# Hybrid transformer block: Fourier, latent attention and convolution branches, gated FFN

A Trainium2 kernel in Tile, and a series of changes to it. Each change is traced through the code, then its result is given.

The kernel computes adaptive-norm modulation, three gated mixing branches (a Fourier transform, latent attention over 512 tokens plus 256 context keys, and a 3-tap convolution), an output projection and a SiLU-gated FFN. Most matmul operands are split into a high and a low F32R part, and `mm3` accumulates three products per block in PSUM; ScalarE and VectorE do most of the splitting, and GpSimd takes some SBUF-only operations. Tiles come from pools, most of which open and close with a phase, and tiles sharing a tag rotate over a fixed number of slots, such as the 8 `yt` slots of `ypool`. In the attention phase the generator `prep(hp)` issues the projections and transposes of one head pair step by step, while `scores`, `transp` and `weigh` work on the pair before it. Semaphores are generated from the tile accesses, and through the first phase the SP queue keeps code order.

## The inputs

The reference program's inputs, by name, type and shape:

~~~text
x: float32 [1, 512, 2048]
c: float32 [1, 2048]
ctx: float32 [1, 256, 2048]
c_ctx: float32 [2048]
w_ada: float32 [1, 2048, 12288]
b_ada: float32 [1, 12288]
norm_mix: float32 [1, 2048]
norm_ffn: float32 [1, 2048]
w_in: float32 [1, 2048, 9024]
b_gate: float32 [1, 6144]
q_a_norm: float32 [1, 512]
kv_a_norm: float32 [1, 256]
w_uq: float32 [1, 512, 1536]
w_ukv: float32 [1, 256, 2048]
q_norm: float32 [1, 192]
k_norm: float32 [1, 192]
w_f_out: float32 [1, 512, 2048]
w_mla_out: float32 [1, 1024, 2048]
conv_w: float32 [1, 3, 512]
w_conv_out: float32 [1, 512, 2048]
w_out: float32 [1, 2048, 2048]
w_ffn_gate: float32 [1, 2048, 5632]
w_ffn_up: float32 [1, 2048, 5632]
w_ffn_down: float32 [1, 5632, 2048]
~~~

## The kernel

This version passes the check below.

~~~python
import math
from contextlib import ExitStack
import concourse.bass as bass
import concourse.tile as tile
from concourse import mybir
from concourse.masks import make_identity
from concourse._compat import with_exitstack
F32 = mybir.dt.float32
F32R = mybir.dt.float32r
BF16 = mybir.dt.bfloat16
AF = mybir.ActivationFunctionType
ALU = mybir.AluOpType
AX = mybir.AxisListType
PS = bass.MemoryType.PSUM
DR = bass.MemoryType.DRAM
P = 128
T = 512
D = 2048
KT = D // P
NCTX = 256
DFF = 5632
H = 8
NOPE = 128
ROPE = 64
KEYS = T + NCTX
OFF_CQ, OFF_CKV, OFF_CX, OFF_CB, OFF_CC, OFF_G = 512, 1024, 1344, 1856, 2368, 2880
EPS = 1e-6
@with_exitstack
def hybrid_block(ctx: ExitStack, tc: tile.TileContext, I, out):
    nc = tc.nc
    mul, add, sub = ALU.mult, ALU.add, ALU.subtract
    w_ada, w_in = I["w_ada"][0], I["w_in"][0]
    w_uq, w_ukv = I["w_uq"][0], I["w_ukv"][0]
    const = ctx.enter_context(tc.tile_pool(name="const", bufs=1))
    tmp = ctx.enter_context(tc.tile_pool(name="tmp", bufs=3))
    small = ctx.enter_context(tc.tile_pool(name="small", bufs=2))
    ypool = ctx.enter_context(tc.tile_pool(name="ypool", bufs=8))
    dram = ctx.enter_context(tc.tile_pool(name="dram", bufs=1, space=DR))
    def t2(name="t2"):
        return tmp.tile([P, 512], F32, tag="t2", name=name)
    def yt(name, dt):
        return ypool.tile([P, 2, 512], dt, tag="yt", name=name)
    def tk(t):
        return slice(t * P, (t + 1) * P)
    def split_load(src, a, n):
        raw = stage.tile([P, a, n], F32, tag="raw", name="raw")
        nc.sync.dma_start(raw, src)
        hi = stage.tile([P, a, n], F32R, tag="whi", name="whi")
        lo = stage.tile([P, a, n], F32R, tag="wlo", name="wlo")
        nc.scalar.copy(hi, raw)
        nc.vector.tensor_tensor(lo, raw, hi.bitcast(F32), op=sub)
        return hi, lo
    def wblk(w, k0, nk, c0, n):
        return split_load(w[k0 * P:(k0 + nk) * P, c0:c0 + n].rearrange("(k p) n -> p k n", p=P), nk, n)
    def mm3(ps, a, b, start, stop):
        nc.tensor.matmul(ps, a[0], b[0], start=start, stop=False)
        nc.tensor.matmul(ps, a[1], b[0], start=False, stop=False)
        nc.tensor.matmul(ps, a[0], b[1], start=False, stop=stop)
    def split_to(hi, lo, src):
        nc.scalar.copy(hi, src)
        nc.vector.tensor_tensor(lo, src, hi.bitcast(F32), op=sub)
    ident = const.tile([P, P], F32, name="ident")
    make_identity(nc, ident)
    ones = const.tile([P, P], F32, name="ones")
    nc.vector.memset(ones, 1.0)
    sel = const.tile([P, 2, P], F32R, name="sel")
    nc.gpsimd.memset(sel.bitcast(F32), 0.0)
    for i in range(2):
        nc.scalar.copy(sel[:, i, i:i + 1], ones[:, :1])
    mhalf = const.tile([P, 8], F32, name="mhalf")
    nc.vector.memset(mhalf, -0.5)
    cols = const.tile([P, P], F32, name="cols")
    cols2 = const.tile([P, P], F32, name="cols2")
    C_C, C_CC, C_NM, C_NF, C_BG, C_QA, C_KVA, C_QN, C_KN = 0, 16, 32, 48, 64, 112, 116, 118, 119
    C2_BA, C2_CW = 0, 96
    def rsq(dst, v):
        nc.gpsimd.tensor_tensor(dst, v, mhalf[:, :v.shape[-1]], op=ALU.pow)
    silc = const.tile([P, 32], F32, name="silc")
    modc = const.tile([P, 4, 16], F32, name="modc")
    a2 = const.tile([P, 16], F32, name="a2")
    AL = const.tile([P, KT, 2], F32, name="AL")
    SH = const.tile([P, KT, 2], F32, name="SH")
    gqk = const.tile([P, 1], F32, name="gqk")
    st_q = const.tile([P, 4], F32, name="st_q")
    rcq = const.tile([P, 4], F32, name="rcq")
    rcq2 = const.tile([P, 4], F32, name="rcq2")
    st_kv = const.tile([P, 6], F32, name="st_kv")
    rkv = const.tile([P, 6], F32, name="rkv")
    rkv2 = const.tile([P, 6], F32, name="rkv2")
    krss = const.tile([P, 6], F32, name="krss")
    krot = const.tile([P, 6, ROPE], F32, name="krot")
    spx = [dram.tile([P, 2, 512], F32, name=f"spx{i}") for i in range(8)]
    spa = [dram.tile([P, 512], F32, name=f"spa{i}") for i in range(KT)]
    spg = [dram.tile([P, 512], F32, name=f"spg{i}") for i in range(KT)]
    actx = ExitStack()
    actp = actx.enter_context(tc.tile_pool(name="act1", bufs=16, reuse_waits="tile"))
    stage = actx.enter_context(tc.tile_pool(name="stage1", bufs=3, reuse_waits="tile"))
    sx = ExitStack()
    spool = sx.enter_context(tc.tile_pool(name="spool", bufs=6, reuse_waits="tile"))
    rx = ExitStack()
    rawpool = rx.enter_context(tc.tile_pool(name="rawpool", bufs=5, side="right", reuse_waits="tile"))
    psx = ExitStack()
    psp = psx.enter_context(tc.tile_pool(name="ps0", bufs=5, space=PS, reuse_waits="tile"))
    def bank(tag, name, bufs):
        return psp.tile([P, 512], F32, tag=tag, name=name, bufs=bufs)
    def act(name, dt):
        return actp.tile([P, 2, 512], dt, tag="act", name=name)
    order = ExitStack()
    order.enter_context(tc.manual_schedule(engines={mybir.EngineType.SP}))
    xs = small.tile([P, 4, 2], F32, name="xs", bufs=1)
    xT = [yt(f"xT{i}", F32) for i in range(8)]
    def load_tok(src, nt, half, ss, poolf):
        r = []
        for t in range(nt):
            x = poolf()
            nc.sync.dma_start(x, src[t * P:(t + 1) * P, half * 1024:(half + 1) * 1024])
            r.append(x)
        tok_stats(r, half, ss)
        return r
    def tok_stats(r, half, ss):
        for t, x in enumerate(r):
            junk = tmp.tile([P, 1024], BF16, tag="junk", name="junk", bufs=1)
            nc.scalar.activation(junk, x, AF.Square, accum_out=ss[:, t, half:half + 1])
    xr_ = [load_tok(I["x"][0], 4, 0, xs, lambda: spool.tile([P, 1024], F32, tag="s", name="xtok")),
           load_tok(I["x"][0], 4, 1, xs, lambda: actp.tile([P, 1024], F32, tag="act", name="xtok"))]
    rows = t2("rows")
    rows2 = t2("rows2")
    def load_rows(dst, r0, ap, n):
        (nc.scalar if dst is rows else nc.gpsimd).dma_start(dst[r0:r0 + n, :P], ap)
    load_rows(rows, C_C, I["c"].rearrange("o (k p) -> (o k) p", p=P), 16)
    load_rows(rows, C_CC, I["c_ctx"].rearrange("(k p) -> k p", p=P), 16)
    load_rows(rows, C_NM, I["norm_mix"].rearrange("o (k p) -> (o k) p", p=P), 16)
    load_rows(rows, C_NF, I["norm_ffn"].rearrange("o (k p) -> (o k) p", p=P), 16)
    load_rows(rows, C_BG, I["b_gate"].rearrange("o (k p) -> (o k) p", p=P), 48)
    load_rows(rows, C_QA, I["q_a_norm"].rearrange("o (k p) -> (o k) p", p=P), 4)
    load_rows(rows, C_KVA, I["kv_a_norm"].rearrange("o (k p) -> (o k) p", p=P), 2)
    load_rows(rows, C_QN, I["q_norm"][:, :NOPE], 1)
    load_rows(rows, C_KN, I["k_norm"][:, :NOPE], 1)
    load_rows(rows2, C2_BA, I["b_ada"].rearrange("o (k p) -> (o k) p", p=P), 96)
    load_rows(rows2, C2_CW, I["conv_w"][0].rearrange("w (k p) -> (w k) p", p=P), 12)
    def x_tr(half):
        r = xr_[half]
        for k in range(8):
            kt = half * 8 + k
            pt = bank("tp", "ptx", 2)
            for t in range(4):
                nc.tensor.transpose(pt[:, t * P:(t + 1) * P], r[t][:, k * P:(k + 1) * P], ident)
            if half == 0 or k % 2 == 0:
                nc.vector.tensor_copy(xT[kt // 2][:, kt % 2], pt)
            else:
                nc.scalar.copy(xT[kt // 2][:, kt % 2], pt)
    x_tr(0)
    pt = bank("tp", "pt", 2)
    nc.tensor.transpose(pt[:, :120], rows[:120, :P], ident[:120, :120])
    nc.vector.tensor_copy(cols[:, :120], pt[:, :120])
    pt = bank("tp", "pt", 2)
    nc.tensor.transpose(pt[:, :108], rows2[:108, :P], ident[:108, :108])
    nc.vector.tensor_copy(cols2[:, :108], pt[:, :108])
    nc.scalar.activation(silc, cols[:, :32], AF.Silu)
    nc.vector.tensor_tensor(gqk, cols[:, C_QN:C_QN + 1], cols[:, C_KN:C_KN + 1], op=mul)
    cst = [actp.tile([P, 8, P], F32R, tag="act", name=f"cst{i}") for i in range(2)]
    for i in range(2):
        nc.gpsimd.memset(cst[i].bitcast(F32), 0.0)
        for l in range(2):
            s = silc[:, 16 * l + 8 * i:16 * l + 8 * i + 8]
            nc.scalar.copy(cst[i][:, :, 2 * l], s)
            nc.vector.tensor_tensor(cst[i][:, :, 2 * l + 1], s, cst[i][:, :, 2 * l].bitcast(F32), op=sub)
    x_tr(1)
    def bcast_rows(dst, rs, n):
        pt = bank("tp", "ptb", 2)
        for t in range(n):
            dg = small.tile([P, P], F32, tag="dg", name="dg", bufs=2)
            nc.vector.tensor_scalar(dg, ident, rs[:, t:t + 1], None, op0=mul)
            nc.tensor.matmul(pt[:, t * P:(t + 1) * P], ones, dg, start=True, stop=True)
        nc.vector.tensor_copy(dst, pt[:, :n * P])
    def row_rstd(ss, n, width):
        ms = small.tile([P, 8], F32, tag="ms", name="ms")
        nc.vector.tensor_tensor(ms[:, :n], ss[:, :, 0], ss[:, :, 1], op=add)
        nc.vector.tensor_scalar(ms[:, :n], ms[:, :n], 1.0 / width, EPS, op0=mul, op1=add)
        rs = small.tile([P, 8], F32, tag="rs", name="rs")
        rsq(rs[:, :n], ms[:, :n])
        return rs
    rbc = spool.tile([P, 512], F32, tag="rbc", name="rbc", bufs=1)
    bcast_rows(rbc, row_rstd(xs, 4, D), 4)
    hh = [None] * 8
    hl = [None] * 8
    hch = [None] * 4
    hcl = [None] * 4
    rbc_c = spool.tile([P, NCTX], F32, tag="rbcc", name="rbc_c", bufs=1)
    POOL_UNITS = (0, 2, 4)
    fps = [bank("ps", f"fps{t}", 5) for t in range(4)]
    fq = []
    def f_step(n=1):
        for _ in range(n):
            if fq:
                c, j, t, fw = fq.pop(0)
                mm3(fps[t], (hh[c][:, j, tk(t)], hl[c][:, j, tk(t)]), fw,
                    c == 0 and j == 0, c == 7 and j == 1)
    for c in range(8):
        gv = bank("gv", "gv", 1) if c % 2 else bank("ps", "gv", 5)
        late = []
        for k2 in range(8):
            if k2 % 2:
                raw = stage.tile([P, 2, 2, 256], F32, tag="raw", name="raws")
            else:
                raw = rawpool.tile([P, 2, 2, 256], F32, tag="raws", name="raws", bufs=4)
            for s in range(2):
                nc.sync.dma_start(raw[:, :, s], w_ada[k2 * 256:(k2 + 1) * 256, s * D + c * 256:s * D + (c + 1) * 256]
                                  .rearrange("(k p) n -> p k n", p=P))
            rf = raw.rearrange("p k s n -> p k (s n)")
            hi = stage.tile([P, 2, 512], F32R, tag="whi", name="whi")
            lo = stage.tile([P, 2, 512], F32R, tag="wlo", name="wlo")
            nc.scalar.copy(hi, rf)
            eng = nc.gpsimd if k2 in POOL_UNITS else nc.vector
            eng.tensor_tensor(lo, rf, hi.bitcast(F32), op=sub)
            for j in range(2):
                kt = 2 * k2 + j
                nc.tensor.matmul(gv, cst[kt // 8][:, kt % 8], hi[:, j], start=kt == 0, stop=False)
            late.append((k2, lo))
            f_step()
            if len(late) > 1 or k2 == 7:
                for u, lo in late:
                    for j in range(2):
                        kt = 2 * u + j
                        nc.tensor.matmul(gv, cst[kt // 8][:, kt % 8], lo[:, j], start=False, stop=kt == KT - 1)
                late = []
        g4 = t2("g4")
        nc.vector.tensor_copy(g4[:4], gv[:4])
        pt = bank("tp", "ptg", 2)
        for j in range(4):
            nc.tensor.transpose(pt[:, 4 * j:4 * j + 4], g4[:4, j * P:(j + 1) * P], ident[:4, :4])
        gs = small.tile([P, 4, 2, 2], F32, tag="gs", name="gs")
        nc.vector.tensor_copy(gs.rearrange("p a b c -> p (a b c)"), pt[:, :16])
        g2 = small.tile([P, 4, 2], F32, tag="g2", name="g2")
        nc.vector.tensor_tensor(g2, gs[:, :, :, 0], gs[:, :, :, 1], op=add)
        for l in range(2):
            nc.vector.tensor_tensor(SH[:, 2 * c:2 * c + 2, l], g2[:, 0:2, l],
                                    cols2[:, C2_BA + 2 * c:C2_BA + 2 * c + 2], op=add)
            nc.vector.tensor_tensor(g2[:, 2:4, l], g2[:, 2:4, l],
                                    cols2[:, C2_BA + 16 + 2 * c:C2_BA + 16 + 2 * c + 2], op=add)
            nc.vector.scalar_tensor_tensor(AL[:, 2 * c:2 * c + 2, l], g2[:, 2:4, l], 1.0,
                                           cols[:, C_NM + 2 * c:C_NM + 2 * c + 2], op0=add, op1=mul)
        hh[c] = act(f"hh{c}", F32R)
        hl[c] = act(f"hl{c}", F32R)
        for j in range(2):
            kt = 2 * c + j
            u = t2("u")
            nc.vector.scalar_tensor_tensor(u, xT[c][:, j], AL[:, kt, 0:1], rbc, op0=mul, op1=mul)
            nc.scalar.activation(hh[c][:, j], u, AF.Identity, bias=SH[:, kt, 0:1])
            nc.vector.scalar_tensor_tensor(hl[c][:, j], u, SH[:, kt, 0:1], hh[c][:, j].bitcast(F32), op0=add, op1=sub)
        rawf = stage.tile([P, 2, 512], F32, tag="raw", name="rawf")
        nc.sync.dma_start(rawf, w_in[2 * c * P:2 * (c + 1) * P, 0:512].rearrange("(k p) n -> p k n", p=P))
        for j in range(2):
            fhi = rawpool.tile([P, 512], F32R, tag="fhi", name="fhi", bufs=3)
            flo = rawpool.tile([P, 512], F32R, tag="flo", name="flo", bufs=3)
            split_to(fhi, flo, rawf[:, j])
            fq += [(c, j, t, (fhi, flo)) for t in range(4)]
    f_step(8)
    Fh = [spool.tile([P, 2, 512], F32R, tag="s", name=f"Fh{i}") for i in range(2)]
    Fl = [spool.tile([P, 2, 512], F32R, tag="s", name=f"Fl{i}") for i in range(2)]
    for t in range(4):
        split_to(Fh[t // 2][:, t % 2], Fl[t // 2][:, t % 2], fps[t])
    def hk(kt, sl=slice(None)):
        return hh[kt // 2][:, kt % 2, sl], hl[kt // 2][:, kt % 2, sl]
    mod_steps = []
    mod_acc = [None]
    def mod_step(b, kt):
        raw = stage.tile([P, 1024], F32, tag="raw", name="raw")
        nc.sync.dma_start(raw, w_ada[kt * P:(kt + 1) * P, 2 * D + b * 1024:2 * D + (b + 1) * 1024])
        if kt == 0:
            mod_acc[0] = apool.tile([P, 1024], F32, tag="macc", name="macc", bufs=1)
            nc.vector.tensor_scalar(mod_acc[0], raw, silc[:, 0:1], None, op0=mul)
        else:
            nc.vector.scalar_tensor_tensor(mod_acc[0], raw, silc[:, kt:kt + 1], mod_acc[0], op0=mul, op1=add)
        if kt == KT - 1:
            acc = mod_acc[0]
            pt = bank("tp", "ptm", 2)
            hi = stage.tile([P, 2, 512], F32R, tag="whi", name="mhi")
            lo = stage.tile([P, 2, 512], F32R, tag="wlo", name="mlo")
            split_to(hi, lo, acc.rearrange("p (a n) -> p a n", a=2))
            for i in range(2):
                nc.tensor.matmul(pt, sel[:, i], hi[:, i], start=i == 0, stop=False)
                nc.tensor.matmul(pt, sel[:, i], lo[:, i], start=False, stop=i == 1)
            r2 = t2("r2")
            nc.vector.tensor_copy(r2[:2], pt[:2])
            pc = bank("tp", "ptn", 2)
            for j in range(4):
                nc.tensor.transpose(pc[:, 2 * j:2 * j + 2], r2[:2, tk(j)], ident[:2, :2])
            m, k0 = b // 2, (b % 2) * 8
            nc.vector.tensor_tensor(modc[:, m, k0:k0 + 8].rearrange("p (i j) -> p j i", i=2),
                                    pc[:, :8].rearrange("p (j i) -> p j i", i=2),
                                    cols2[:, C2_BA + 32 + b * 8:C2_BA + 40 + b * 8].rearrange("p (i j) -> p j i", i=2), op=add)
    for b in range(8):
        for kt in range(KT):
            mod_steps.append((b, kt))
    def mods(n=1):
        for _ in range(n):
            if mod_steps:
                mod_step(*mod_steps.pop(0))
    rx.close()
    cqx = ExitStack()
    cqp = cqx.enter_context(tc.tile_pool(name="cqp", bufs=4, side="right", reuse_waits="tile"))
    cqr = [spool.tile([P, 2, 512], F32, tag="s", name=f"cqr{i}") for i in range(2)]
    ctok = [[None, None], [None, None]]
    cqps = [bank("ps", f"cqp{t}", 5) for t in range(4)]
    for k2 in range(8):
        w = wblk(w_in, 2 * k2, 2, OFF_CQ, 512)
        nc.sync.dma_start(spx[k2], xT[k2])
        if 2 <= k2 < 6:
            i, t = (k2 - 2) // 2, k2 % 2
            ctok[i][t] = ypool.tile([P, 1024], F32, tag="yt", name="ctok")
            nc.sync.dma_start(ctok[i][t], I["ctx"][0][tk(t), i * 1024:(i + 1) * 1024])
        for j in range(2):
            kt = 2 * k2 + j
            for t in range(4):
                mm3(cqps[t], hk(kt, tk(t)), (w[0][:, j], w[1][:, j]), kt == 0, kt == KT - 1)
    for t in range(4):
        junk = tmp.tile([P, 1024], BF16, tag="junk", name="junk", bufs=1)
        nc.scalar.activation(junk[:, :512], cqps[t], AF.Square, accum_out=st_q[:, t:t + 1])
        nc.vector.tensor_copy(cqr[t // 2][:, t % 2], cqps[t])
    nc.vector.tensor_scalar(st_q, st_q, 1.0 / 512, EPS, op0=mul, op1=add)
    rsq(rcq, st_q)
    nc.vector.scalar_tensor_tensor(rcq2, rcq, 1.0 / 192, rcq, op0=mul, op1=mul)
    cqT = [[cqp.tile([P, 512], F32R, tag="cq3", name=f"cqT{j}{s}", bufs=8) for s in range(2)] for j in range(4)]
    for j in range(4):
        g = cols[:, C_QA + j:C_QA + j + 1]
        pt = bank("tp", "ptq", 2)
        for t in range(4):
            nc.tensor.transpose(pt[:, tk(t)], cqr[t // 2][:, t % 2, j * P:(j + 1) * P], ident)
        nc.scalar.activation(cqT[j][0], pt, AF.Copy, scale=g)
        nc.vector.scalar_tensor_tensor(cqT[j][1], pt, g, cqT[j][0].bitcast(F32), op0=mul, op1=sub)
    order.close()
    cs = small.tile([P, 2, 2], F32, name="cs", bufs=1)
    for half in range(2):
        tok_stats(ctok[half], half, cs)
    bcast_rows(rbc_c, row_rstd(cs, 2, D), 2)
    for q in range(4):
        hch[q] = ypool.tile([P, 4, NCTX], F32R, tag="yt", name=f"hch{q}")
        hcl[q] = ypool.tile([P, 4, NCTX], F32R, tag="yt", name=f"hcl{q}")
        for j2 in range(2):
            pt = bank("tp", "ptc", 2)
            for j in range(2):
                for t in range(2):
                    k = (4 * q + 2 * j2 + j) % 8
                    nc.tensor.transpose(pt[:, j * 256 + t * P:j * 256 + (t + 1) * P], ctok[q // 2][t][:, tk(k)], ident)
            for j in range(2):
                kt = 4 * q + 2 * j2 + j
                hj = hch[q][:, 2 * j2 + j]
                u = t2("uc")
                nc.vector.scalar_tensor_tensor(u[:, :NCTX], pt[:, j * 256:j * 256 + 256], AL[:, kt, 1:2], rbc_c, op0=mul, op1=mul)
                nc.scalar.activation(hj, u[:, :NCTX], AF.Identity, bias=SH[:, kt, 1:2])
                nc.vector.scalar_tensor_tensor(hcl[q][:, 2 * j2 + j], u[:, :NCTX], SH[:, kt, 1:2], hj.bitcast(F32),
                                               op0=add, op1=sub)
    kvp = [bank("ps", f"kvp{t}", 5) for t in range(5)] + [bank("gv", "kvp5", 1)]
    for k2 in range(8):
        w = wblk(w_in, 2 * k2, 2, OFF_CKV, 320)
        for j in range(2):
            kt = 2 * k2 + j
            ww = (w[0][:, j], w[1][:, j])
            for t in range(6):
                lhs = hk(kt, tk(t)) if t < 4 else (hch[kt // 4][:, kt % 4, tk(t - 4)], hcl[kt // 4][:, kt % 4, tk(t - 4)])
                mm3(kvp[t][:, :320], lhs, ww, kt == 0, kt == KT - 1)
    kvr = [spool.tile([P, 3, 320], F32, tag="s", name=f"kvr{i}") for i in range(2)]
    for t in range(6):
        junk = tmp.tile([P, 1024], BF16, tag="junk", name="junk", bufs=1)
        nc.scalar.activation(junk[:, :256], kvp[t][:, :256], AF.Square, accum_out=st_kv[:, t:t + 1])
        nc.scalar.activation(junk[:, :64], kvp[t][:, 256:320], AF.Square, accum_out=krss[:, t:t + 1])
        nc.vector.tensor_copy(kvr[t // 3][:, t % 3], kvp[t][:, :320])
    psx.close()
    psx = ExitStack()
    psp = psx.enter_context(tc.tile_pool(name="ps1", bufs=6, space=PS, reuse_waits="tile"))
    gx = ExitStack()
    gpool = gx.enter_context(tc.tile_pool(name="gpool", bufs=8, side="right", reuse_waits="tile"))
    nc.vector.tensor_scalar(st_kv, st_kv, 1.0 / 256, EPS, op0=mul, op1=add)
    rsq(rkv, st_kv)
    nc.vector.scalar_tensor_tensor(rkv2, rkv, 1.0 / 192, rkv, op0=mul, op1=mul)
    nc.vector.tensor_scalar(krss, krss, 1.0 / 192, EPS, op0=mul, op1=add)
    def rope_tables(pool, gain, name):
        cs = t2("rcs")[:, :256].rearrange("p (t s f) -> p t s f", t=4, s=2)
        nc.sync.dma_start(cs, I["rope"].rearrange("(t p) (s f) -> p t s f", p=P, s=2))
        gb = const.tile([P, ROPE], F32, name="gb" + name)
        nc.sync.dma_start(gb, gain[0, NOPE:].partition_broadcast(P))
        C = pool.tile([P, 4, ROPE], F32, tag="C" + name, name="C" + name, bufs=1)
        S = pool.tile([P, 4, ROPE], F32, tag="S" + name, name="S" + name, bufs=1)
        g1 = gb[:, 0:32].unsqueeze(1).broadcast_to([P, 4, 32])
        g2 = gb[:, 32:64].unsqueeze(1).broadcast_to([P, 4, 32])
        nc.vector.tensor_tensor(C[:, :, :32], cs[:, :, 0], g1, op=mul)
        nc.vector.tensor_tensor(C[:, :, 32:], cs[:, :, 0], g2, op=mul)
        nc.vector.scalar_tensor_tensor(S[:, :, :32], cs[:, :, 1], -1.0, g2, op0=mul, op1=mul)
        nc.vector.tensor_tensor(S[:, :, 32:], cs[:, :, 1], g1, op=mul)
        return C, S, gb
    Ck, Sk, gk = rope_tables(gpool, I["k_norm"], "k")
    for t in range(6):
        kr = kvr[t // 3][:, t % 3, 256:320]
        if t < 4:
            a = small.tile([P, 2, ROPE], F32, tag="ra", name="ra")
            b = small.tile([P, 2, ROPE], F32, tag="rb", name="rb")
            nc.vector.tensor_tensor(a[:, 0], kr, Ck[:, t], op=mul)
            nc.vector.tensor_tensor(b[:, 0, :32], kr[:, 32:], Sk[:, t, :32], op=mul)
            nc.vector.tensor_tensor(b[:, 0, 32:], kr[:, :32], Sk[:, t, 32:], op=mul)
            nc.vector.tensor_tensor(krot[:, t], a[:, 0], b[:, 0], op=add)
        else:
            nc.vector.tensor_tensor(krot[:, t], kr, gk, op=mul)
    ckvT = [[cqp.tile([P, KEYS], F32R, tag="cq2", name=f"ckvT{j}{s}", bufs=4) for s in range(2)] for j in range(2)]
    for j in range(2):
        g = cols[:, C_KVA + j:C_KVA + j + 1]
        for (t0, nt) in ((0, 4), (4, 2)):
            pt = bank("tp", "ptk", 2)
            for t in range(t0, t0 + nt):
                nc.tensor.transpose(pt[:, tk(t - t0)], kvr[t // 3][:, t % 3, j * P:(j + 1) * P], ident)
            dst = slice(t0 * P, (t0 + nt) * P)
            nc.scalar.activation(ckvT[j][0][:, dst], pt[:, :nt * P], AF.Copy, scale=g)
            nc.vector.scalar_tensor_tensor(ckvT[j][1][:, dst], pt[:, :nt * P], g, ckvT[j][0][:, dst].bitcast(F32),
                                           op0=mul, op1=sub)
    TH = T // 2 + 2
    G = [ypool.tile([P, 2, 2, TH], F32R, tag="yt", name=f"G{g}") for g in range(4)]
    for tr in range(2):
        gp = [bank("ps", f"gp{g}", 6) for g in range(4)]
        for u in range(2):
            w = split_load(I["dft_t"][tr, u * 256:(u + 1) * 256].rearrange("(k p) n -> p k n", p=P), 2, TH)
            for j in range(2):
                t = 2 * u + j
                for g in range(4):
                    gsl = tk(g)
                    mm3(gp[g][:, :TH], (Fh[u][:, j, gsl], Fl[u][:, j, gsl]), (w[0][:, j], w[1][:, j]), t == 0, t == 3)
        for g in range(4):
            split_to(G[g][:, 0, tr], G[g][:, 1, tr], gp[g][:, :TH])
    dc = split_load(I["dft_c"].rearrange("s p n -> p s n"), 2, P)
    fTh = [yt(f"fTh{i}", F32R) for i in range(2)]
    fTl = [yt(f"fTl{i}", F32R) for i in range(2)]
    for g in range(4):
        pa = bank("ps", "pa", 6)
        pb = bank("ps", "pb", 6)
        mm3(pa[:, :TH], (dc[0][:, 0], dc[1][:, 0]), (G[g][:, 0, 0], G[g][:, 1, 0]), True, True)
        mm3(pb[:, :TH], (dc[0][:, 1], dc[1][:, 1]), (G[g][:, 0, 1], G[g][:, 1, 1]), True, True)
        sa = t2("sa")
        f = t2("f")
        nc.scalar.copy(sa[:, :257], pa[:, :257])
        nc.vector.tensor_tensor(f[:, :257], sa[:, :257], pb[:, :257], op=sub)
        nc.vector.tensor_tensor(f[:, 257:512], sa[:, 255:0:-1], pb[:, 255:0:-1], op=add)
        split_to(fTh[g // 2][:, g % 2], fTl[g // 2][:, g % 2], f)
    gx.close()
    sx.close()
    ax = ExitStack()
    apool = ax.enter_context(tc.tile_pool(name="apool", bufs=2, side="right", reuse_waits="tile"))
    def proj_pair(w, c0, nkt, rhs, name, side=0):
        pp = [bank("ps", name, 6) for _ in range(2)]
        for k0 in range(0, nkt, 4):
            ww = wblk(w, k0, 4, c0, 256)
            mods(side)
            for k in range(4):
                kt = k0 + k
                for n in range(2):
                    mm3(pp[n], (ww[0][:, k, tk(n)], ww[1][:, k, tk(n)]), rhs(kt), kt == 0, kt == nkt - 1)
        return pp
    vTh = [yt(f"vTh{i}", F32R) for i in range(2)]
    vTl = [yt(f"vTl{i}", F32R) for i in range(2)]
    for i in range(2):
        cc = proj_pair(w_in, OFF_CC + 256 * i, KT, hk, "pcc", 1)
        cx = proj_pair(w_in, OFF_CX + 256 * i, KT, hk, "pcx", 1)
        ys = []
        for n in range(2):
            ct = 2 * i + n
            wv = [cols2[:, C2_CW + 4 * k + ct:C2_CW + 4 * k + ct + 1] for k in range(3)]
            uu = apool.tile([P, 512], F32, tag="cu", name="cu", bufs=2)
            yy = apool.tile([P, 512], F32, tag="cy", name="cy", bufs=2)
            nc.scalar.copy(uu, cc[n])
            nc.vector.tensor_tensor(uu, uu, cx[n], op=mul)
            nc.scalar.activation(yy, uu, AF.Copy, scale=wv[1])
            nc.vector.scalar_tensor_tensor(yy[:, 1:], uu[:, :511], wv[0], yy[:, 1:], op0=mul, op1=add)
            nc.vector.scalar_tensor_tensor(yy[:, :511], uu[:, 1:], wv[2], yy[:, :511], op0=mul, op1=add)
            ys.append(yy)
        cb = proj_pair(w_in, OFF_CB + 256 * i, KT, hk, "pcb", 1)
        for n in range(2):
            nc.vector.tensor_tensor(ys[n], ys[n], cb[n], op=mul)
            split_to(vTh[i][:, n], vTl[i][:, n], ys[n])
    def fk(kt):
        return fTh[kt // 2][:, kt % 2], fTl[kt // 2][:, kt % 2]
    def vk(kt):
        return vTh[kt // 2][:, kt % 2], vTl[kt // 2][:, kt % 2]
    def gate(b, j, n, pp):
        s = apool.tile([P, 512], F32, tag="sg", name="sg", bufs=4)
        nc.scalar.activation(s, pp, AF.Sigmoid, bias=cols[:, C_BG + b * 16 + 2 * j + n:C_BG + b * 16 + 2 * j + n + 1])
        return s
    for j in range(8):
        c0 = 256 * j
        g0 = proj_pair(w_in, OFF_G + c0, KT, hk, "pg0", 1)
        s0 = [gate(0, j, n, g0[n]) for n in range(2)]
        yf = proj_pair(I["w_f_out"][0], c0, 4, fk, "pyf", 1)
        for n in range(2):
            nc.vector.tensor_tensor(s0[n], s0[n], yf[n], op=mul)
        g2_ = proj_pair(w_in, OFF_G + 2 * D + c0, KT, hk, "pg2", 1)
        s2 = [gate(2, j, n, g2_[n]) for n in range(2)]
        yc = proj_pair(I["w_conv_out"][0], c0, 4, vk, "pyc")
        for n in range(2):
            nc.vector.tensor_tensor(s2[n], s2[n], yc[n], op=mul)
            nc.gpsimd.tensor_tensor(s0[n], s0[n], s2[n], op=add)
            nc.sync.dma_start(spa[2 * j + n], s0[n])
        g1 = proj_pair(w_in, OFF_G + D + c0, KT, hk, "pg1", 1)
        for n in range(2):
            s1 = gate(1, j, n, g1[n])
            nc.sync.dma_start(spg[2 * j + n], s1)
    mods(200)
    ax.close()
    actx.close()
    psx.close()
    bx = ExitStack()
    bpool = bx.enter_context(tc.tile_pool(name="bpool", bufs=4, reuse_waits="tile"))
    stage = bx.enter_context(tc.tile_pool(name="stageb", bufs=2, reuse_waits="tile"))
    rpool = bx.enter_context(tc.tile_pool(name="rpool", bufs=2, side="right", reuse_waits="tile"))
    psx = ExitStack()
    psp = psx.enter_context(tc.tile_pool(name="ps2", bufs=2, space=PS, reuse_waits="tile"))
    Cq, Sq, _ = rope_tables(rpool, I["q_norm"], "q")
    heads = {}
    def prep(hp):
        kT = [bpool.tile([P, 3, KEYS], F32R, tag="kT", name=f"kT{s}") for s in range(2)]
        vv = [[bpool.tile([P, 3, 2, P], F32R, tag="vh", name=f"vh{u}"),
               ypool.tile([P, 3, 2, P], F32R, tag="yt", name=f"vl{u}")] for u in range(2)]
        qT = [bpool.tile([P, 3, 512], F32R, tag="qT", name=f"qT{s}") for s in range(2)]
        sq = small.tile([P, 4, 2], F32, tag="sq", name="sq")
        qsc = small.tile([P, 4, 2], F32, tag="qsc", name="qsc")
        heads[hp] = (qT, kT, vv, qsc, yt(f"at{hp}", F32))
        W = {}
        def kv_mm(t):
            if t == 0:
                W["kv"] = wblk(w_ukv, 0, 2, hp * 512, 512)
            kvw = W["kv"]
            ps = bank("mm", "kvps", 2)
            for kt in range(2):
                mm3(ps, (ckvT[kt][0][:, tk(t)], ckvT[kt][1][:, tk(t)]), (kvw[0][:, kt], kvw[1][:, kt]), kt == 0, kt == 1)
            p3 = ps.rearrange("p (h s d) -> p h s d", h=2, s=2)
            ss = small.tile([P, 2], F32, tag="kss", name="kss")
            junk = tmp.tile([P, 1024], BF16, tag="junk", name="junk", bufs=1)
            for h in range(2):
                nc.scalar.activation(junk[:, :P], p3[:, h, 0], AF.Square, accum_out=ss[:, h:h + 1])
            nc.vector.tensor_scalar(ss, ss, rkv2[:, t:t + 1], krss[:, t:t + 1], op0=mul, op1=add)
            rk = small.tile([P, 2], F32, tag="rk", name="rk")
            rsq(rk, ss)
            vh, vl = vv[t // 3][0][:, t % 3], vv[t // 3][1][:, t % 3]
            nc.scalar.activation(vh, p3[:, :, 1], AF.Copy, scale=rkv[:, t:t + 1])
            nc.vector.scalar_tensor_tensor(vl, p3[:, :, 1], rkv[:, t:t + 1], vh.bitcast(F32), op0=mul, op1=sub)
            kn = small.tile([P, 2], F32, tag="kn", name="kn")
            nc.vector.tensor_scalar(kn, rk, rkv[:, t:t + 1], None, op0=mul)
            ks = t2("ks")
            for h in range(2):
                nc.scalar.activation(ks[:, tk(h)], p3[:, h, 0], AF.Copy, scale=kn[:, h:h + 1])
                nc.vector.tensor_scalar(ks[:, 256 + 64 * h:320 + 64 * h], krot[:, t], rk[:, h:h + 1], None, op0=mul)
            return ks
        def kv_tr(t, ks):
            pt = bank("tp", "ptk", 2)
            for i in range(3):
                nc.tensor.transpose(pt[:, tk(i)], ks[:, tk(i)], ident)
            pn = pt[:, :256].rearrange("p (a b) -> p a b", a=2)
            kh, kl = kT[0][:, :2, tk(t)], kT[1][:, :2, tk(t)]
            nc.scalar.activation(kh, pn, AF.Copy, scale=gqk)
            nc.vector.scalar_tensor_tensor(kl, pn, gqk, kh.bitcast(F32), op0=mul, op1=sub)
            split_to(kT[0][:, 2, tk(t)], kT[1][:, 2, tk(t)], pt[:, 256:384])
        def q_mm(t):
            if t == 0:
                W["q"] = [wblk(w_uq, 2 * i, 2, hp * 384, 384) for i in range(2)]
            ps = bank("mm", "qps", 2)
            for kt in range(4):
                w = W["q"][kt // 2]
                mm3(ps[:, :384], (cqT[kt][0][:, tk(t)], cqT[kt][1][:, tk(t)]), (w[0][:, kt % 2], w[1][:, kt % 2]), kt == 0, kt == 3)
            p3 = ps[:, :384].rearrange("p (h d) -> p h d", h=2)
            junk = tmp.tile([P, 1024], BF16, tag="junk", name="junk", bufs=1)
            for h in range(2):
                nc.scalar.activation(junk[:, :192], p3[:, h], AF.Square, accum_out=sq[:, t, h:h + 1])
            qs = t2("qs")
            nc.scalar.copy(qs[:, :256].rearrange("p (h d) -> p h d", h=2), p3[:, :, :NOPE])
            ra = small.tile([P, 2, ROPE], F32, tag="ra", name="ra")
            rb = small.tile([P, 2, ROPE], F32, tag="rb", name="rb")
            x1, x2 = p3[:, :, 128:160], p3[:, :, 160:192]
            nc.vector.tensor_tensor(ra, p3[:, :, 128:192], Cq[:, t].unsqueeze(1).broadcast_to([P, 2, ROPE]), op=mul)
            nc.vector.tensor_tensor(rb[:, :, :32], x2, Sq[:, t, :32].unsqueeze(1).broadcast_to([P, 2, 32]), op=mul)
            nc.vector.tensor_tensor(rb[:, :, 32:], x1, Sq[:, t, 32:].unsqueeze(1).broadcast_to([P, 2, 32]), op=mul)
            nc.vector.tensor_tensor(qs[:, 256:384].rearrange("p (h d) -> p h d", h=2), ra, rb, op=add)
            return qs
        def q_tr(t, qs):
            pt = bank("tp", "ptq", 2)
            for i in range(3):
                nc.tensor.transpose(pt[:, tk(i)], qs[:, tk(i)], ident)
            split_to(qT[0][:, :, tk(t)], qT[1][:, :, tk(t)], pt[:, :384].rearrange("p (a b) -> p a b", a=3))
            if t == 3:
                for u in range(4):
                    nc.vector.tensor_scalar(sq[:, u], sq[:, u], rcq2[:, u:u + 1], EPS, op0=mul, op1=add)
                rsq(qsc.rearrange("p a b -> p (a b)"), sq.rearrange("p a b -> p (a b)"))
                for u in range(4):
                    nc.vector.tensor_scalar(qsc[:, u], qsc[:, u], rcq[:, u:u + 1], 192.0 ** -0.5, op0=mul, op1=mul)
        prev = None
        for mmf, trf, n in ((kv_mm, kv_tr, 6), (q_mm, q_tr, 4)):
            for t in range(n):
                r = mmf(t)
                if prev is not None:
                    prev[0](*prev[1:])
                prev = (trf, t, r)
                yield
        prev[0](*prev[1:])
        yield
    def scores(i):
        hp, h, qt = i // 8, i // 4 % 2, i % 4
        qT, kT, vv, qsc, at = heads[hp]
        sc = psp.tile([P, 2, 512], F32, tag="sc", name="sc", bufs=2)
        r = slice(64 * h, 64 * h + 64)
        for half in range(2):
            ksl = slice(384 * half, 384 * half + 384)
            o = sc[:, half, :384]
            mm3(o, (qT[0][:, h, tk(qt)], qT[1][:, h, tk(qt)]), (kT[0][:, h, ksl], kT[1][:, h, ksl]), True, False)
            mm3(o, (qT[0][r, 2, tk(qt)], qT[1][r, 2, tk(qt)]), (kT[0][r, 2, ksl], kT[1][r, 2, ksl]), False, True)
        s3 = sc[:, :, :384]
        mx = small.tile([P, 1], F32, tag="mx", name="mx")
        nc.vector.reduce_max(mx, s3, axis=AX.XY)
        nb = small.tile([P, 1], F32, tag="nb", name="nb")
        nc.vector.tensor_scalar(nb, mx, qsc[:, qt, h:h + 1], -1.0, op0=mul, op1=mul)
        pr = rpool.tile([P, 2, 384], F32, tag="pr", name="pr")
        sm = small.tile([P, 1], F32, tag="sm", name="sm")
        nc.scalar.activation(pr, s3, AF.Exp, bias=nb, scale=qsc[:, qt, h:h + 1], accum_out=sm)
        ri = small.tile([P, 1], F32, tag="ri", name="ri")
        nc.vector.reciprocal(ri, sm)
        nc.vector.tensor_scalar(pr, pr, ri, None, op0=mul)
        return pr
    def transp(i, pr, PT):
        for half in range(2):
            pt = bank("tp", "ptp", 2)
            for b in range(3):
                nc.tensor.transpose(pt[:, tk(b)], pr[:, half, tk(b)], ident)
            p3t = pt[:, :384].rearrange("p (a b) -> p a b", a=3)
            split_to(PT[half][0][:, :, tk(i % 2)], PT[half][1][:, :, tk(i % 2)], p3t)
    def weigh(i, PT):
        hp, h, qp = i // 8, i // 4 % 2, i % 4 // 2
        vv, at = heads[hp][2], heads[hp][4]
        av = bank("mm", "avps", 2)
        for kt in range(6):
            v = vv[kt // 3]
            mm3(av[:, :256], (v[0][:, kt % 3, h], v[1][:, kt % 3, h]), (PT[kt // 3][0][:, kt % 3], PT[kt // 3][1][:, kt % 3]),
                kt == 0, kt == 5)
        nc.scalar.copy(at[:, h, 256 * qp:256 * qp + 256], av[:, :256])
    if True:
        for _ in prep(0):
            pass
        NI = 4 * H
        nxt = iter(())
        PTs = {}
        prs = {0: scores(0)}
        for i in range(NI):
            if i % 8 == 0 and i // 8 + 1 < H // 2:
                nxt = prep(i // 8 + 1)
            if i % 2 == 0:
                PTs[i // 2] = [[rpool.tile([P, 3, 256], F32R, tag=f"PT{s}", name=f"PT{s}", bufs=3) for s in range(2)]
                               for _ in range(2)]
            if i + 1 < NI:
                prs[i + 1] = scores(i + 1)
            if i % 2 == 0 and i > 0:
                weigh(i - 1, PTs.pop(i // 2 - 1))
            next(nxt, None)
            transp(i, prs.pop(i), PTs[i // 2])
            if i % 8 in (0, 1, 3, 5):
                next(nxt, None)
        weigh(NI - 1, PTs.pop(NI // 2 - 1))
    psx.close()
    bx.close()
    cqx.close()
    act2x = ExitStack()
    actp = act2x.enter_context(tc.tile_pool(name="act2", bufs=16, reuse_waits="tile"))
    stage = act2x.enter_context(tc.tile_pool(name="stage2", bufs=3, reuse_waits="tile"))
    ex = ExitStack()
    ep = ex.enter_context(tc.tile_pool(name="ep1", bufs=2, side="right", reuse_waits="tile"))
    psx = ExitStack()
    psp = psx.enter_context(tc.tile_pool(name="ps3", bufs=6, space=PS, reuse_waits="tile"))
    ath, atl = [], []
    for hp in range(H // 2):
        ath.append(ep.tile([P, 2, 512], F32R, tag="ath", name=f"ath{hp}", bufs=4))
        atl.append(ep.tile([P, 2, 512], F32R, tag="atl", name=f"atl{hp}", bufs=4))
        for h in range(2):
            split_to(ath[hp][:, h], atl[hp][:, h], heads[hp][4][:, h])
    def ak(kt):
        return ath[kt // 2][:, kt % 2], atl[kt // 2][:, kt % 2]
    mh, ml = [], []
    for j in range(8):
        mh.append(act(f"mh{j}", F32R))
        ml.append(act(f"ml{j}", F32R))
        ld = []
        for n in range(2):
            g = ep.tile([P, 512], F32, tag="lg", name="lg", bufs=4)
            a = ep.tile([P, 512], F32, tag="la", name="la", bufs=4)
            nc.sync.dma_start(g, spg[2 * j + n])
            nc.sync.dma_start(a, spa[2 * j + n])
            ld.append((g, a))
        ym = proj_pair(I["w_mla_out"][0], 256 * j, 8, ak, "pym")
        for n in range(2):
            g, a = ld[n]
            nc.vector.tensor_tensor(g, g, ym[n], op=mul)
            nc.gpsimd.tensor_tensor(a, a, g, op=add)
            split_to(mh[j][:, n], ml[j][:, n], a)
    def mk(kt):
        return mh[kt // 2][:, kt % 2], ml[kt // 2][:, kt % 2]
    ex.close()
    ex = ExitStack()
    ep = ex.enter_context(tc.tile_pool(name="ep2", bufs=2, side="right", reuse_waits="tile"))
    xn = [None] * 8
    xa = [None] * 8
    sqa = ep.tile([P, 512], F32, tag="sqa", name="sqa", bufs=1)
    nc.vector.scalar_tensor_tensor(a2, modc[:, 2], 1.0, cols[:, C_NF:C_NF + 16], op0=add, op1=mul)
    pms = bank("tp", "pms", 2)
    def sumsq(s, start, stop):
        for t in range(4):
            nc.tensor.matmul(pms[:, t:t + 1], s[:, tk(t)], ones[:, :1], start=start and t == 0, stop=stop and t == 3)
    for j in range(8):
        xr = ep.tile([P, 2, 512], F32, tag="xr", name="xr", bufs=2)
        nc.sync.dma_start(xr, spx[j])
        po = proj_pair(I["w_out"][0], 256 * j, KT, mk, "pwo")
        xn[j] = yt(f"xn{j}", F32)
        xa[j] = ep.tile([P, 2, 512], F32, tag="xa", name=f"xa{j}", bufs=8)
        if j == 7:
            sumsq(sqa, True, False)
        for n in range(2):
            kt = 2 * j + n
            nc.vector.scalar_tensor_tensor(xn[j][:, n], po[n], modc[:, 0, kt:kt + 1], xr[:, n], op0=mul, op1=add)
            if kt == 0:
                nc.scalar.activation(sqa, xn[j][:, n], AF.Square)
            else:
                s = t2("sq2")
                nc.scalar.activation(s, xn[j][:, n], AF.Square)
                if j < 7:
                    nc.gpsimd.tensor_tensor(sqa, sqa, s, op=add)
                else:
                    sumsq(s, False, n == 1)
        for n in range(2):
            nc.scalar.activation(xa[j][:, n], xn[j][:, n], AF.Copy, scale=a2[:, 2 * j + n:2 * j + n + 1])
    ms = small.tile([P, 8], F32, tag="ms", name="ms")
    nc.vector.tensor_scalar(ms[:, :4], pms[:, :4], 1.0 / D, EPS, op0=mul, op1=add)
    rs = small.tile([P, 8], F32, tag="rs", name="rs")
    rsq(rs[:, :4], ms[:, :4])
    rb2 = bank("tp", "ptb", 2)
    for t in range(4):
        dg = ep.tile([P, P], F32, tag="dg2", name="dg2", bufs=4)
        nc.vector.tensor_scalar(dg, ident, rs[:, t:t + 1], None, op0=mul)
        nc.tensor.matmul(rb2[:, tk(t)], ones, dg, start=True, stop=True)
    h2h, h2l = [], []
    for c in range(8):
        h2h.append(act(f"h2h{c}", F32R))
        h2l.append(act(f"h2l{c}", F32R))
        for j in range(2):
            kt = 2 * c + j
            u = t2("u2")
            nc.vector.tensor_tensor(u, xa[c][:, j], rb2, op=mul)
            nc.scalar.activation(h2h[c][:, j], u, AF.Identity, bias=modc[:, 1, kt:kt + 1])
            nc.vector.scalar_tensor_tensor(h2l[c][:, j], u, modc[:, 1, kt:kt + 1], h2h[c][:, j].bitcast(F32), op0=add, op1=sub)
    def h2k(kt):
        return h2h[kt // 2][:, kt % 2], h2l[kt // 2][:, kt % 2]
    ex.close()
    ep = act2x.enter_context(tc.tile_pool(name="ep3", bufs=2, side="right", reuse_waits="tile"))
    def gate_up(c):
        r = []
        for i in range(2):
            n0 = c * 512 + i * 256
            pg = proj_pair(I["w_ffn_gate"][0], n0, KT, h2k, "pfg")
            sg = []
            for n in range(2):
                s = ep.tile([P, 512], F32, tag="sg", name="sgf", bufs=4)
                nc.scalar.activation(s, pg[n], AF.Silu)
                sg.append(s)
            pu = proj_pair(I["w_ffn_up"][0], n0, KT, h2k, "pfu")
            for n in range(2):
                nc.vector.tensor_tensor(sg[n], sg[n], pu[n], op=mul)
                ah = ep.tile([P, 512], F32R, tag="fah", name="fah", bufs=8)
                al = ep.tile([P, 512], F32R, tag="fal", name="fal", bufs=8)
                split_to(ah, al, sg[n])
                r.append((ah, al))
        return r
    def down(c, a, last):
        for j in range(8):
            pp = [bank("ps", "pfd", 6) for _ in range(2)]
            ww = wblk(I["w_ffn_down"][0], 4 * c, 4, 256 * j, 256)
            for k in range(4):
                for n in range(2):
                    mm3(pp[n], (ww[0][:, k, tk(n)], ww[1][:, k, tk(n)]), a[k], k == 0, k == 3)
            for n in range(2):
                kt = 2 * j + n
                nc.vector.scalar_tensor_tensor(xn[j][:, n], pp[n], modc[:, 3, kt:kt + 1], xn[j][:, n], op0=mul, op1=add)
            if last:
                ot = ep.tile([P, 4, 256], F32, tag="ot", name="ot", bufs=2)
                for t2_ in range(2):
                    pt = bank("tp", "pto", 2)
                    for q in range(2):
                        for n in range(2):
                            nc.tensor.transpose(pt[:, q * 256 + n * P:q * 256 + (n + 1) * P],
                                                xn[j][:, n, tk(2 * t2_ + q)], ident)
                    dst = ot[:, 2 * t2_:2 * t2_ + 2].rearrange("p a b -> p (a b)")
                    if t2_ == 0:
                        nc.vector.tensor_copy(dst, pt)
                    else:
                        nc.scalar.copy(dst, pt)
                nc.sync.dma_start(out[:, 256 * j:256 * j + 256].rearrange("(t p) d -> p t d", p=P), ot)
    NCH = DFF // 512
    prev = gate_up(0)
    for c in range(1, NCH):
        cur = gate_up(c)
        down(c - 1, prev, False)
        prev = cur
    down(NCH - 1, prev, True)
    psx.close()
    act2x.close()
_INS = ["x", "c", "ctx", "c_ctx", "w_ada", "b_ada", "norm_mix", "norm_ffn", "w_in", "b_gate", "q_a_norm", "kv_a_norm",
        "w_uq", "w_ukv", "q_norm", "k_norm", "w_f_out", "w_mla_out", "conv_w", "w_conv_out", "w_out",
        "w_ffn_gate", "w_ffn_up", "w_ffn_down"]
def _tables():
    import numpy as np
    t = np.arange(T)
    inv = (np.float32(10000.0) ** (-np.arange(16, dtype=np.float32) / np.float32(16))).astype(np.float32)
    ang = np.concatenate([(t // 64)[:, None].astype(np.float32) * inv, (t % 64)[:, None].astype(np.float32) * inv], axis=1)
    rope = np.concatenate([np.cos(ang), np.sin(ang)], axis=1).astype(np.float32)
    a = 2 * np.pi * ((t[:, None] * np.arange(T // 2 + 2)[None]) % T) / T
    dft_t = np.stack([np.cos(a), np.sin(a)]).astype(np.float32)
    n = np.arange(P)
    b = 2 * np.pi * ((n[:, None] * n[None]) % P) / P
    dft_c = (np.stack([np.cos(b), np.sin(b)]) / math.sqrt(T * P)).astype(np.float32)
    return {"rope": rope, "dft_t": dft_t, "dft_c": dft_c}
def kernel(**inputs):
    import numpy as _np
    import concourse.bacc as _bacc
    import concourse.tile as _tile
    from concourse import mybir as _mybir
    from concourse.bass_utils import run_bass_kernel_spmd as _run
    nc = _bacc.Bacc("TRN2", target_bir_lowering=False, num_devices=1)
    arrays, aps = {}, {}
    given = {n: inputs[n] for n in _INS}
    given.update(_tables())
    for name, v in given.items():
        a = _np.ascontiguousarray(v)
        arrays[f"in_{name}_dram"] = a
        aps[name] = nc.dram_tensor(f"in_{name}_dram", a.shape, _mybir.dt.from_np(a.dtype), kind="ExternalInput").ap()
    o = nc.dram_tensor("out_0_dram", (T, D), _mybir.dt.from_np(_np.dtype("float32")), kind="ExternalOutput").ap()
    with _tile.TileContext(nc, schedule_with_timeline_sim=True) as tc:
        hybrid_block(tc, aps, o)
    r = _run(nc, [arrays], core_ids=[0])
    return r.results[0]["out_0_dram"].reshape(1, T, D)
~~~

## The check

Each version is built for the chip and then run in the instruction-level simulator with its race detector on. The run must end, and the outputs must be finite and agree with the reference within bounds. A version can fail by a data race (a PSUM bank conflict among them), a semaphore race, a deadlock, NaN or inf, wrong values, a read of memory that it has not written, or a refusal by the build. The simulator fills memory that was never written with NaN and refuses most reads of bytes that still belong to an earlier tile. Tile gives a tile its slot at its first write; tiles of one tag take their slots in the order in which the code first writes them, while other ready work may be reordered; a deadlock over slots is found when the kernel is built.

## Change 1, to the kernel above

~~~diff
--- before.py
+++ after.py
@@ -63,10 +63,6 @@
     make_identity(nc, ident)
     ones = const.tile([P, P], F32, name="ones")
     nc.vector.memset(ones, 1.0)
-    sel = const.tile([P, 2, P], F32R, name="sel")
-    nc.gpsimd.memset(sel.bitcast(F32), 0.0)
-    for i in range(2):
-        nc.scalar.copy(sel[:, i, i:i + 1], ones[:, :1])
     mhalf = const.tile([P, 8], F32, name="mhalf")
     nc.vector.memset(mhalf, -0.5)
     cols = const.tile([P, P], F32, name="cols")
@@ -441,8 +437,13 @@
         split_to(fTh[g // 2][:, g % 2], fTl[g // 2][:, g % 2], f)
     gx.close()
     sx.close()
+    kv0p = cqx.enter_context(tc.tile_pool(name="kv0p", bufs=2, side="right", reuse_waits="tile"))
     ax = ExitStack()
     apool = ax.enter_context(tc.tile_pool(name="apool", bufs=2, side="right", reuse_waits="tile"))
+    sel = apool.tile([P, 2, P], F32R, tag="sel", bufs=1, name="sel")
+    nc.gpsimd.memset(sel.bitcast(F32), 0.0)
+    for i in range(2):
+        nc.scalar.copy(sel[:, i, i:i + 1], ones[:, :1])
     def proj_pair(w, c0, nkt, rhs, name, side=0):
         pp = [bank("ps", name, 6) for _ in range(2)]
         for k0 in range(0, nkt, 4):
@@ -501,6 +502,10 @@
             s1 = gate(1, j, n, g1[n])
             nc.sync.dma_start(spg[2 * j + n], s1)
     mods(200)
+    raw = stage.tile([P, 2, 512], F32, tag="raw", name="raw")
+    nc.sync.dma_start(raw, w_ukv[:, :512].rearrange("(k p) n -> p k n", p=P))
+    kv0 = [kv0p.tile([P, 2, 512], F32R, tag="kv0", name=f"kv0{s}", bufs=2) for s in range(2)]
+    split_to(kv0[0], kv0[1], raw)
     ax.close()
     actx.close()
     psx.close()
@@ -511,19 +516,20 @@
     psx = ExitStack()
     psp = psx.enter_context(tc.tile_pool(name="ps2", bufs=2, space=PS, reuse_waits="tile"))
     Cq, Sq, _ = rope_tables(rpool, I["q_norm"], "q")
-    heads = {}
+    heads, attn = {}, []
     def prep(hp):
         kT = [bpool.tile([P, 3, KEYS], F32R, tag="kT", name=f"kT{s}") for s in range(2)]
         vv = [[bpool.tile([P, 3, 2, P], F32R, tag="vh", name=f"vh{u}"),
-               ypool.tile([P, 3, 2, P], F32R, tag="yt", name=f"vl{u}")] for u in range(2)]
+               kv0p.tile([P, 3, 2, P], F32R, tag="kv0", name=f"vl{u}", bufs=2) if hp == H // 2 - 1
+               else ypool.tile([P, 3, 2, P], F32R, tag="yt", name=f"vl{u}")] for u in range(2)]
         qT = [bpool.tile([P, 3, 512], F32R, tag="qT", name=f"qT{s}") for s in range(2)]
         sq = small.tile([P, 4, 2], F32, tag="sq", name="sq")
         qsc = small.tile([P, 4, 2], F32, tag="qsc", name="qsc")
-        heads[hp] = (qT, kT, vv, qsc, yt(f"at{hp}", F32))
+        heads[hp] = (qT, kT, vv, qsc)
         W = {}
         def kv_mm(t):
             if t == 0:
-                W["kv"] = wblk(w_ukv, 0, 2, hp * 512, 512)
+                W["kv"] = kv0 if hp == 0 else wblk(w_ukv, 0, 2, hp * 512, 512)
             kvw = W["kv"]
             ps = bank("mm", "kvps", 2)
             for kt in range(2):
@@ -533,18 +539,18 @@
             junk = tmp.tile([P, 1024], BF16, tag="junk", name="junk", bufs=1)
             for h in range(2):
                 nc.scalar.activation(junk[:, :P], p3[:, h, 0], AF.Square, accum_out=ss[:, h:h + 1])
-            nc.vector.tensor_scalar(ss, ss, rkv2[:, t:t + 1], krss[:, t:t + 1], op0=mul, op1=add)
+            nc.gpsimd.tensor_scalar(ss, ss, rkv2[:, t:t + 1], krss[:, t:t + 1], op0=mul, op1=add)
             rk = small.tile([P, 2], F32, tag="rk", name="rk")
             rsq(rk, ss)
             vh, vl = vv[t // 3][0][:, t % 3], vv[t // 3][1][:, t % 3]
             nc.scalar.activation(vh, p3[:, :, 1], AF.Copy, scale=rkv[:, t:t + 1])
             nc.vector.scalar_tensor_tensor(vl, p3[:, :, 1], rkv[:, t:t + 1], vh.bitcast(F32), op0=mul, op1=sub)
             kn = small.tile([P, 2], F32, tag="kn", name="kn")
-            nc.vector.tensor_scalar(kn, rk, rkv[:, t:t + 1], None, op0=mul)
+            nc.gpsimd.tensor_scalar(kn, rk, rkv[:, t:t + 1], None, op0=mul)
             ks = t2("ks")
             for h in range(2):
                 nc.scalar.activation(ks[:, tk(h)], p3[:, h, 0], AF.Copy, scale=kn[:, h:h + 1])
-                nc.vector.tensor_scalar(ks[:, 256 + 64 * h:320 + 64 * h], krot[:, t], rk[:, h:h + 1], None, op0=mul)
+                nc.gpsimd.tensor_scalar(ks[:, 256 + 64 * h:320 + 64 * h], krot[:, t], rk[:, h:h + 1], None, op0=mul)
             return ks
         def kv_tr(t, ks):
             pt = bank("tp", "ptk", 2)
@@ -599,7 +605,7 @@
         yield
     def scores(i):
         hp, h, qt = i // 8, i // 4 % 2, i % 4
-        qT, kT, vv, qsc, at = heads[hp]
+        qT, kT, vv, qsc = heads[hp]
         sc = psp.tile([P, 2, 512], F32, tag="sc", name="sc", bufs=2)
         r = slice(64 * h, 64 * h + 64)
         for half in range(2):
@@ -628,13 +634,16 @@
             split_to(PT[half][0][:, :, tk(i % 2)], PT[half][1][:, :, tk(i % 2)], p3t)
     def weigh(i, PT):
         hp, h, qp = i // 8, i // 4 % 2, i % 4 // 2
-        vv, at = heads[hp][2], heads[hp][4]
+        vv = heads[hp][2]
+        if hp == len(attn):
+            attn.append((yt(f"ath{hp}", F32R), yt(f"atl{hp}", F32R)))
         av = bank("mm", "avps", 2)
         for kt in range(6):
             v = vv[kt // 3]
             mm3(av[:, :256], (v[0][:, kt % 3, h], v[1][:, kt % 3, h]), (PT[kt // 3][0][:, kt % 3], PT[kt // 3][1][:, kt % 3]),
                 kt == 0, kt == 5)
-        nc.scalar.copy(at[:, h, 256 * qp:256 * qp + 256], av[:, :256])
+        o = slice(256 * qp, 256 * qp + 256)
+        split_to(attn[hp][0][:, h, o], attn[hp][1][:, h, o], av[:, :256])
     if True:
         for _ in prep(0):
             pass
@@ -652,9 +661,9 @@
                 prs[i + 1] = scores(i + 1)
             if i % 2 == 0 and i > 0:
                 weigh(i - 1, PTs.pop(i // 2 - 1))
+            transp(i, prs.pop(i), PTs[i // 2])
             next(nxt, None)
-            transp(i, prs.pop(i), PTs[i // 2])
-            if i % 8 in (0, 1, 3, 5):
+            if i % 8 in (1,3,5,6):
                 next(nxt, None)
         weigh(NI - 1, PTs.pop(NI // 2 - 1))
     psx.close()
@@ -667,14 +676,8 @@
     ep = ex.enter_context(tc.tile_pool(name="ep1", bufs=2, side="right", reuse_waits="tile"))
     psx = ExitStack()
     psp = psx.enter_context(tc.tile_pool(name="ps3", bufs=6, space=PS, reuse_waits="tile"))
-    ath, atl = [], []
-    for hp in range(H // 2):
-        ath.append(ep.tile([P, 2, 512], F32R, tag="ath", name=f"ath{hp}", bufs=4))
-        atl.append(ep.tile([P, 2, 512], F32R, tag="atl", name=f"atl{hp}", bufs=4))
-        for h in range(2):
-            split_to(ath[hp][:, h], atl[hp][:, h], heads[hp][4][:, h])
     def ak(kt):
-        return ath[kt // 2][:, kt % 2], atl[kt // 2][:, kt % 2]
+        return attn[kt // 2][0][:, kt % 2], attn[kt // 2][1][:, kt % 2]
     mh, ml = [], []
     for j in range(8):
         mh.append(act(f"mh{j}", F32R))
~~~

The change stages the first `w_ukv` block in `kv0`, puts the last pair's `vl` tiles in those slots, splits attention output straight into `ath`/`atl` from `ypool`, moves `sel`, shifts small operations to GpSimd and re-times `prep`. Two things are to be checked: whether every `yt` slot that `ath`/`atl` need is released in time, and whether `prep` has issued `q_tr(3)` before `scores` first uses that pair.

Tag `yt` has 8 slots, and in the attention phase 14 tiles of it are written: six `vl` tiles for pairs 0 to 2 and eight `ath`/`atl` tiles. Pair `hp`'s `ath`/`atl` are first written by `weigh(8*hp+1)` at `i = 8*hp+2`; its `vl` tiles are last read by `weigh(8*hp+7)` at `i = 8*hp+8`. Pairs 0 and 1's `vl` with `ath0`, `atl0` take 6 slots. Pair 2's `vl` and `ath1`, `atl1` take the 2 free ones and pair 0's 2, released by `weigh(7)` at `i = 8`. `ath2`, `atl2` (`i = 18`) take pair 1's, released at 16; `ath3`, `atl3` (`i = 26`) take pair 2's, released at 24. Pair 3's `vl` use the `kv0` slots, last read in `prep(0)`. Every release is issued first.

`prep` yields after each of ten `mmf` calls; the eleventh `next` issues `q_tr(3)`. Iterations with `i % 8` from 0 to 6 give 7 calls plus 4 for `(1,3,5,6)`, hence 11. The next pair's `scores` is first issued at `i % 8 == 7`, after them all. The moved GpSimd operations touch only SBUF. Only `mod_step` reads `sel`, and no step is left after `mods(200)`, ahead of `ax.close()`.

Verdict: it passes the check.

Result: the version passed the check.

## Change 2, on top of change 1

~~~diff
--- before.py
+++ after.py
@@ -539,18 +539,18 @@
             junk = tmp.tile([P, 1024], BF16, tag="junk", name="junk", bufs=1)
             for h in range(2):
                 nc.scalar.activation(junk[:, :P], p3[:, h, 0], AF.Square, accum_out=ss[:, h:h + 1])
-            nc.gpsimd.tensor_scalar(ss, ss, rkv2[:, t:t + 1], krss[:, t:t + 1], op0=mul, op1=add)
+            nc.vector.tensor_scalar(ss, ss, rkv2[:, t:t + 1], krss[:, t:t + 1], op0=mul, op1=add)
             rk = small.tile([P, 2], F32, tag="rk", name="rk")
             rsq(rk, ss)
             vh, vl = vv[t // 3][0][:, t % 3], vv[t // 3][1][:, t % 3]
             nc.scalar.activation(vh, p3[:, :, 1], AF.Copy, scale=rkv[:, t:t + 1])
             nc.vector.scalar_tensor_tensor(vl, p3[:, :, 1], rkv[:, t:t + 1], vh.bitcast(F32), op0=mul, op1=sub)
             kn = small.tile([P, 2], F32, tag="kn", name="kn")
-            nc.gpsimd.tensor_scalar(kn, rk, rkv[:, t:t + 1], None, op0=mul)
+            nc.vector.tensor_scalar(kn, rk, rkv[:, t:t + 1], None, op0=mul)
             ks = t2("ks")
             for h in range(2):
                 nc.scalar.activation(ks[:, tk(h)], p3[:, h, 0], AF.Copy, scale=kn[:, h:h + 1])
-                nc.gpsimd.tensor_scalar(ks[:, 256 + 64 * h:320 + 64 * h], krot[:, t], rk[:, h:h + 1], None, op0=mul)
+                nc.vector.tensor_scalar(ks[:, 256 + 64 * h:320 + 64 * h], krot[:, t], rk[:, h:h + 1], None, op0=mul)
             return ks
         def kv_tr(t, ks):
             pt = bank("tp", "ptk", 2)
@@ -657,6 +657,7 @@
             if i % 2 == 0:
                 PTs[i // 2] = [[rpool.tile([P, 3, 256], F32R, tag=f"PT{s}", name=f"PT{s}", bufs=3) for s in range(2)]
                                for _ in range(2)]
+            next(nxt, None)
             if i + 1 < NI:
                 prs[i + 1] = scores(i + 1)
             if i % 2 == 0 and i > 0:
~~~

The change returns three `tensor_scalar` operations in `kv_mm` from GpSimd to VectorE and adds a `next(nxt, None)` before `scores(i + 1)` in each iteration. Two things are to be checked: whether the `vh` slots that a new pair's `kv_mm(0)` writes can be released when the last `weigh` reading them is issued later, and whether the `mm` banks still rotate without a circular wait.

Tag `vh` has 4 slots and each pair takes 2, so pair 2's `vh0` needs a slot of pair 0. At `i = 8` the new call issues `kv_mm(0)` of pair 2 first, then come `scores(9)` and `weigh(7)`, the last reader of pair 0's `vh`. `weigh(7)` reads pair 0's values and `PTs` entry 3, finished by `transp(7)` at `i = 7`; nothing it reads comes from `kv_mm(0)`. The pending `vh` write can therefore wait while the matmuls of `weigh(7)` run and release the slot. At `i = 16` pair 3 waits likewise on `weigh(15)`.

Tag `mm` has 2 banks. `kvps` of that `kv_mm(0)` keeps one until its `vh`, `vl` and `ks` copies have read it. Only one call precedes `weigh(7)` in the iteration, so `avps` needs just the other bank. Pair 1's eleven calls ended at `i = 4`, and `avps` of `weigh(5)` is emptied by the `split_to` issued at `i = 6`. That bank frees without help from the waiting `vh` write, so `weigh(7)` proceeds and the chain has no circle.

Verdict: it passes the check.

Result: the version passed the check.

## Change 3, on top of change 2

~~~diff
--- before.py
+++ after.py
@@ -663,8 +663,7 @@
             if i % 2 == 0 and i > 0:
                 weigh(i - 1, PTs.pop(i // 2 - 1))
             transp(i, prs.pop(i), PTs[i // 2])
-            next(nxt, None)
-            if i % 8 in (1,3,5,6):
+            if i % 8 in (1,4,7):
                 next(nxt, None)
         weigh(NI - 1, PTs.pop(NI // 2 - 1))
     psx.close()
~~~

The change removes the `next(nxt, None)` after `transp` in each iteration and moves the remaining conditional call to iterations where `i % 8` is 1, 4 or 7. Two things are to be checked: whether `prep` has issued `q_tr(3)`, with its writes of `qT` and `qsc`, before `scores` first reads the next pair, and whether each `prep` generator is exhausted before `nxt` is replaced.

`prep` issues `kv_mm` in calls 1 to 6, `q_mm` in calls 7 to 10 with each transpose one call behind, and `q_tr(3)` in call 11. Only `q_tr(3)` writes `qsc`, first through `rsq(qsc.rearrange(...), ...)` under `if t == 3`. For pair 1 the generator is made at `i = 0`. The call before `scores` gives one step per iteration, and the list `(1,4,7)` adds one at `i = 1` and one at `i = 4` before iteration 7. At `i = 7` the leading call is therefore number 8 + 2 = 10, which issues `q_mm(3)` and `q_tr(2)`.

`scores(8)` comes next. Its matmuls read `kT`, complete since call 7, and `qT` columns `tk(0)`, written by `q_tr(0)` in call 8, so they are sound. The line forming `nb` then reads `qsc[:, qt, h:h + 1]` of pair 1, a tile with no writer so far. Call 11 is made after `transp(7)` in the same iteration: the generator's work is all issued before `nxt` is replaced at `i = 8`, but `qsc` has already been read unwritten.

Verdict: it reads memory that it has not written, or goes out of bounds.

Result: the version read memory that it had not written, or went out of bounds.

~~~text
RuntimeError: Attempt to read data for sbuf tensor qsc_8008 (id: 1224) accessed memory that's uninitialized
~~~
